# A change to a kernel

A Trainium2 kernel in raw Bass. Each change is traced through the code before it is run; then its result is given, and at the end why.

## The inputs

From the reference program:

~~~python
D_MODEL = 1024
BATCH = 1
SEQ = 256
DEPTH = 2
DEC_BATCH = 8
DEC_SEQ = 1
PAST_LEN = 2048
PAGE_SIZE = 128
N_LAYERS_A = (DEPTH + 1) // 2
N_LAYERS_B = DEPTH // 2
DN_HEADS = 8
DN_DK = 128
DN_DV = 128
DN_QK_W = DN_HEADS * DN_DK
DN_V_W = DN_HEADS * DN_DV
CONV_WIDTH = 4
CONV_CH = 2 * DN_QK_W + DN_V_W
CHUNK = 64
POOL_WINDOWS = (2, 4, 8, 16)
POOL_GROUPS = len(POOL_WINDOWS)
POOL_W = D_MODEL
POOL_GW = POOL_W // POOL_GROUPS
POOL_BUF = max(POOL_WINDOWS) - 1
N_MEM = 256
X_HEADS = 4
X_DH = 128
X_W = X_HEADS * X_DH
D_FF = 2816
N_EXPERTS = 8
TOP_K = 2
D_FF_EXPERT = 3584
A_IN_W = CONV_CH + DN_V_W + 2 * DN_HEADS + X_W
A_MIX_W = DN_V_W + X_W
B_IN_W = POOL_W + X_W
B_MIX_W = POOL_W + X_W
EPS = 1e-6
kernel_name = "hybrid_deltanet_pool_memxattn_decode_step"
_drawn_inputs = setup_inputs
def setup_inputs(seed: int = 0) -> dict:
    key = jax.random.key(seed)
    ks = iter(jax.random.split(key, 40))
    def nrm(shape, scale):
        return jax.random.normal(next(ks), shape, jnp.float32) * scale
    def gain(shape):
        return 1.0 + nrm(shape, 0.1)
    na, nb = N_LAYERS_A, N_LAYERS_B
    return {
        'x_prompt': nrm((BATCH, SEQ, D_MODEL), 1.0),
        'x_sample': nrm((DEC_BATCH, DEC_SEQ, D_MODEL), 1.0),
        'state_dn': nrm((na, DEC_BATCH, DN_HEADS, DN_DK, DN_DV), 0.1),
        'state_dn_conv': nrm((na, DEC_BATCH, CONV_WIDTH - 1, CONV_CH), 1.0),
        'state_pool': nrm((nb, DEC_BATCH, POOL_BUF, POOL_W), 1.0),
        'cache_mem_k': nrm((DEPTH, DEC_BATCH, N_MEM, X_HEADS, X_DH), 1.0),
        'cache_mem_v': nrm((DEPTH, DEC_BATCH, N_MEM, X_HEADS, X_DH), 1.0),
        'mem_prompt': nrm((BATCH, N_MEM, D_MODEL), 1.0),
        'a_norm1': gain((na, D_MODEL)),
        'a_w_in': nrm((na, D_MODEL, A_IN_W), D_MODEL ** -0.5),
        'a_conv_w': nrm((na, CONV_WIDTH, CONV_CH), CONV_WIDTH ** -0.5),
        'a_a_log': jnp.log(jax.random.uniform(next(ks), (na, DN_HEADS), jnp.float32, 1.0, 16.0)),
        'a_dt_bias': -4.0 + nrm((na, DN_HEADS), 0.5),
        'a_o_norm': gain((na, DN_DV)),
        'a_w_out': nrm((na, A_MIX_W, D_MODEL), A_MIX_W ** -0.5),
        'a_norm2': gain((na, D_MODEL)),
        'a_ffn_wi': nrm((na, D_MODEL, 2 * D_FF), D_MODEL ** -0.5),
        'a_ffn_wo': nrm((na, D_FF, D_MODEL), D_FF ** -0.5),
        'b_norm1': gain((nb, D_MODEL)),
        'b_w_in': nrm((nb, D_MODEL, B_IN_W), D_MODEL ** -0.5),
        'b_pool_w': nrm((nb, POOL_GROUPS, POOL_GW, POOL_GW), POOL_GW ** -0.5),
        'b_pool_scale': gain((nb, POOL_W)),
        'b_w_out': nrm((nb, B_MIX_W, D_MODEL), B_MIX_W ** -0.5),
        'b_norm2': gain((nb, D_MODEL)),
        'b_router': nrm((nb, D_MODEL, N_EXPERTS), D_MODEL ** -0.5),
        'b_moe_wi': nrm((nb, N_EXPERTS, D_MODEL, 2 * D_FF_EXPERT), D_MODEL ** -0.5),
        'b_moe_wo': nrm((nb, N_EXPERTS, D_FF_EXPERT, D_MODEL), D_FF_EXPERT ** -0.5),
        'm_norm': gain((DEPTH, D_MODEL)),
        'm_w_k': nrm((DEPTH, D_MODEL, X_W), D_MODEL ** -0.5),
        'm_w_v': nrm((DEPTH, D_MODEL, X_W), D_MODEL ** -0.5),
        'final_norm': gain((D_MODEL,)),
    }
def setup_inputs(seed=0):
    import zlib
    import numpy as np
    out = dict(_drawn_inputs(seed))
    spreads = {}
    factors = {}
    for name, (base, spread) in spreads.items():
        noise = np.random.default_rng([zlib.crc32(name.encode()), seed]).standard_normal(out[name].shape)
        drawn = base * np.exp(spread * noise) if base else spread * noise
        out[name] = __import__('jax').numpy.asarray(drawn.astype(out[name].dtype))
    for name, factor in factors.items():
        out[name] = (out[name] * factor).astype(out[name].dtype)
    return out
~~~

## The kernel

This version passes the check below. Parts that the changes do not touch are left out, as marked.

~~~python
from contextlib import ExitStack
import numpy as np
import concourse.bass as bass
from concourse import mybir
F32 = mybir.dt.float32
F32R = mybir.dt.float32r
I32 = mybir.dt.int32
ALU = mybir.AluOpType
ACT = mybir.ActivationFunctionType
AX = mybir.AxisListType.X
P = 128
D = 1024
KD = D // P
SEQ, NS = 256, 8
T = SEQ + NS
H = 8
NCH = SEQ // P
CW = 4
CT = 24
PRE = CW - 1 + SEQ + CW * NS
ACTW = PRE - (CW - 1)
S0 = SEQ + CW - 1
XH = 4
NM = 256
# ... lines 25 to 28 left out
FT = FF // P
# ... lines 30 to 35 left out
PW = 15
PCOL = PW + SEQ + (PW + 1) * NS
EPS = 1e-6
DCH = 2048
DRAW = 2
DSET = 2
ARENA = DRAW * DCH + DSET * 2 * DCH
WREG = 28672
PERX = 42
NUP, NDOWN = 28, 14
XCH = 2048
XRAW = 7
XSET = 3
# ... lines 49 to 59 stand in the diff
DENSE = [(kind, i) for kind, n, _, _ in KINDS for i in range(n)]
ND = len(DENSE)
AT = {c: n for n, c in enumerate(DENSE)}
WIDTH = {kind: w for kind, _, w, _ in KINDS}
SPLIT = {kind: x for kind, _, _, x in KINDS}
HALVED = [n for n, (kind, _) in enumerate(DENSE) if SPLIT[kind]]
TURN = {n: q for q, n in enumerate(HALVED)}
RUN = {n: ("mkv", "a_in").count(k) or 2 * ("a_out", "wi", "wo", "b_in").count(k) or 3 for n, (k, _) in enumerate(DENSE)}
CHUNKS = {"aout": "a_out", "wo": "wo", "bout": "b_out"}
CIDENT, CTRI, CSTRI, CNEG, CLVL = 0, P, 2 * P, 3 * P, 4 * P
# ... lines 70 to 75 left out
GTAP = 65
GALOG = GTAP + CT * CW
GDT = GALOG + H
GN = GDT + H
def build(nc, ins, outs):
    ctx = ExitStack()
    with ctx:
# ... lines 83 to 87 left out
        gains = sb("gains", GN)
        wba = sb("wba", KD * 16)
        router = sb("router", KD * E)
        ones = sb("ones", P)
        epsc = sb("epsc", 1)
        pick = sb("pick", 63)
# ... lines 94 to 96 left out
        ubuf = sb("ubuf", KD * T)
        base = (nc.sbuf_base + 63) // 64 * 64
        sb("weights", WREG + 32)
        def at(name, off, n, dt):
            return nc.alloc_sbuf_tensor_at(name, [P, n], dt, offset=base + 4 * off)
        ring = at("ring", 0, WREG, F32)
# ... lines 103 to 110 left out
        PP = [ctx.enter_context(nc.psum_tensor(f"PP{i}", [P, 1024], F32)) for i in range(4)]
        def bank(b):
            return PP[b // 2][:, (b % 2) * 512:(b % 2) * 512 + 512]
        ident = consts[:, CIDENT:CIDENT + P]
        tri = consts[:, CTRI:CTRI + P]
# ... lines 116 to 120 left out
        def cut(buf, at, n):
            return buf[:, at:at + n]
        arena = ARENA
        pre = cut(ring, arena, CT * PRE).rearrange("p (m c) -> p m c", m=CT)
# ... lines 125 to 135 left out
        uh = [None, at("uh1", arena + 2 * FT * T, KD * T, F32R)]
        ul = [None, at("ul1", arena + 2 * FT * T + KD * T, KD * T, F32R)]
# ... lines 138 to 147 left out
        gen = gat_("gen", 0, GEN)
        uh[0], ul[0] = gat_("uh0", 1056, KD * T, F32R), gat_("ul0", 8968 + 4688, KD * T, F32R)
# ... lines 150 to 154 left out
        cq = cut(gen, 0, XH * T).rearrange("p (m c) -> p m c", m=XH)
        cat = cut(gen, 1056, 12 * T).rearrange("p (m c) -> p m c", m=12)
        mk = [cut(gen, 4224 + 2048 * i, 1024) for i in range(2)]
        mv = [cut(gen, 5248 + 2048 * i, 1024) for i in range(2)]
        convio = cut(gen, 8320, 648)
        SC = 8968
        SCN = GEN - SC
        memT = cut(gen, 1056, KD * NM).rearrange("p (k t) -> p k t", k=KD)
        sq = cut(gen, SC, KD * T)
        rt = cut(gen, SC + 2112, 264)
# ... lines 165 to 179 stand in the diff
        Tb = [cut(gen, SC, 1024), cut(ubuf, 1024, 1024)]
        Ub = [cut(gen, SC + 1024, 1024), cut(ubuf, 0, 1024)]
        vtok = [cut(gen, SC + 2048, 1024), cut(ring, 1024, 1024)]
        ktail = [cut(gen, SC + 3072, 1024), cut(ring, 3072, 1024)]
# ... lines 184 to 228 left out
        posx = cut(ring, tail + 608, 3)
        cnt8 = cut(ring, tail + 624, 16)
        first, far = (cut(ring, tail + 640 + 24 * i, 24) for i in range(2))
        place = cut(ring, tail + 688, 6)
# ... lines 233 to 238 stand in the diff
        rows = nc.dram_tensor("slot_rows", ((NST + 1) * P, D), F32).ap()
        step_rows = rows.rearrange("(a p) n -> a p n", p=P)
# ... lines 241 to 244 left out
        gx, gax, ge, gl, gg, gb = (cut(small, 48 + 24 * i, 24).rearrange("p (t c) -> p t c", t=3)
                                   for i in range(6))
        gea = cut(small, 192, 8)
        gd = cut(small, 200, 128)
        cG, cnG, cdl, ceG, ctail, ceGl, cbeG = (cut(small, 328 + 16 * i, 16) for i in range(7))
        sgb = cut(small, 440, 128)
# ... lines 251 to 254 left out
        sgt = cut(small, 600, 128)
        cgt = cut(small, 728, 32)
        raw_loaded = [sem(f"raw_loaded{i}") for i in range(XRAW)]
        slot_loaded = [sem(f"slot_loaded{i}") for i in range(DRAW)]
        names = {}
        def s(name):
            if name not in names:
                names[name] = sem(name)
            return names[name]
        block = ctx.enter_context(nc.Block())
# ... lines 265 to 271 stand in the diff
            eng.wait_ge(slot_loaded[n % DRAW], 16 * (n // DRAW + 1))
            return draw[n % DRAW][:, 0:WIDTH[DENSE[n][0]]]
# ... lines 274 to 276 left out
        def dense_high(a, n):
            x, q = arrived(a, n), TURN[n]
            if q >= DSET:
                name, count = read_by(HALVED[q - DSET])
                a.wait_ge(s(name), count)
# ... lines 282 to 293 left out
        def new_state(v, r):
            for g in range(4):
                v.wait_ge(s("sd_outer"), 4 * r + g + 1)
                for q in range(4):
                    n = 16 * r + 4 * q + g
                    sl = state[:, n * P:(n + 1) * P]
                    ins_ = v.scalar_tensor_tensor(out=sl, in0=sl, scalar=sgb[:, n:n + 1], in1=bank(4 + g)[:, q * P:(q + 1) * P],
                                                  op0=ALU.mult, op1=ALU.add)
                ins_.then_inc(s("state_new"), 1)
        @block.sync
        def _(sp):
            sp.dma_start(memT, ins["mem"].rearrange("p (k t) -> p k t", k=KD)).then_inc(s("mem_loaded"), 16)
            sp.dma_start(gains[:, :], ins["gains"]).then_inc(s("gains_loaded"), 16)
            for n, (kind, i) in enumerate(DENSE):
                if n == 2:
                    sp.dma_start(hbuf[:, :], ins["x"]).then_inc(s("x_loaded"), 16)
                    sp.dma_start(consts[:, :], ins["consts"]).then_inc(s("consts_loaded"), 16)
                    sp.dma_start(router[:, :], ins["router"]).then_inc(s("consts_loaded"), 16)
# ... lines 312 to 317 stand in the diff
                        sl = slice(x * DCH, (x + 1) * DCH)
                        sp.dma_start(state[:, sl], ins["state"][x]).then_inc(s("state_loaded"), 16)
                if (kind, i) == ("a_out", 0):
# ... lines 321 to 323 left out
                if (kind, i) == ("b_in", 4):
                    sp.wait_ge(s("wo_mm"), 2 * KD)
                    for x in range(4):
                        sp.dma_start(raw_of(x), ins["kc1"][x]).then_inc(raw_loaded[x], 16)
                if (kind, i) == ("b_out", 0):
                    for x in range(4):
                        sp.wait_ge(s("cache_mm"), 9 + x)
                        sp.dma_start(raw_of(x), ins["vc1"][x] if x else ins["pool"][0]).then_inc(raw_loaded[x], 16)
                if n >= DRAW:
                    old = n - DRAW
                    name, count = ("d_lo", TURN[old] + 1) if SPLIT[DENSE[old][0]] else read_by(old)
# ... lines 335 to 364 left out
            for t in range(3):
                n = P if t < 2 else NS
                sp.wait_ge(s("y_done"), t + 1)
                sp.dma_start(outs["y"][t * P:t * P + n], y1[t][0:n, :]).then_inc(s("y_sent"), 16)
# ... lines 369 to 375 left out
        def _(pool):
            pool.memset(ones[:, :], 1.0).then_inc(s("ones_set"), 1)
            pool.memset(epsc[:, :], EPS).then_inc(s("ones_set"), 1)
            pool.memset(pick[:, 0:31], 0.0).then_inc(s("ones_set"), 1)
# ... lines 380 to 399 stand in the diff
                pool.dma_start(step_rows[i].rearrange("p (j n) -> p j n", j=4), zrow.unsqueeze(1).to_broadcast([P, 4, 256]))\
                    .then_inc(s("rows_zeroed"), 16)
            for i in range(4):
                pool.wait_ge(s("state_new"), 4 * (i + 1))
                pool.dma_start(outs["state"][i], state[:, i * DCH:(i + 1) * DCH]).then_inc(s(f"state_stored{i // 2}"), 16)
            pool.wait_ge(s("S_done"), 2)
            pool.dma_start(outs["S"], Sb).then_inc(s("S_stored"), 16)
            pool.wait_ge(s("S_stored"), 16)
            pool.memset(diag_b, 0.0).then_inc(s("diag_zero"), 1)
            pool.dma_start(poolbuf, ins["poolbuf"]).then_inc(s("poolbuf_loaded"), 16)
# ... lines 410 to 437 left out
        def _(a):
            own = [0]
            def link(ins_):
                own[0] += 1
                ins_.then_inc(s("act_own"), 1)
                a.wait_ge(s("act_own"), own[0])
# ... lines 444 to 458 left out
            def next_high(n):
                q = TURN[n] + DSET
                if q < len(HALVED) and RUN[HALVED[q]] == RUN[n]:
                    dense_high(a, HALVED[q])
# ... lines 463 to 473 left out
            for g in range(16):
# ... lines 475 to 489 left out
                if g == 9:
                    high(uh[0], u, T, range(KD), lambda k: a.wait_ge(s("norm_u"), 2 * KD + k + 1))
# ... lines 492 to 494 left out
            a.wait_ge(s("zeroed"), 1)
# ... lines 496 to 498 left out
            a.activation(gb, gba[:, :, 0:8], ACT.Exp, scale=-1.0).then_inc(s("gate_exp"), 1)
            a.activation(gea, gains[:, GALOG:GALOG + H], ACT.Exp).then_inc(s("gate_exp"), 1)
            a.wait_ge(s("gate_ax"), 1)
            link(a.activation(ge, gax, ACT.Exp, scale=-1.0))
            a.activation(gl, ge, ACT.Ln, bias=ones[:, 0:1]).then_inc(s("gate_exp"), 1)
            a.wait_ge(s("convbuf_loaded"), 16)
            smp = pre[:, :, CW - 1 + SEQ:PRE].rearrange("p m (b j) -> p m b j", j=CW)
            for b in range(NS):
                cb = convio[:, 0:576].rearrange("p (m b j) -> p m b j", m=CT, b=NS)
                a.activation(smp[:, :, b, 0:CW - 1], cb[:, :, b, :], ACT.Copy).then_inc(s("conv_rows"), 1)
# ... lines 509 to 536 stand in the diff
            def prompt_exp(l, t):
                a.wait_ge(s("att_max"), 3 * l + t + 1)
                for x in range(XH):
                    a.activation(Pr[l][:, t * 1024 + x * NM:t * 1024 + (x + 1) * NM], PP[t][:, x * NM:(x + 1) * NM], ACT.Exp,
                                 bias=anm[:, t * 4 + x:t * 4 + x + 1], scale=P ** -0.5,
                                 accum_out=asum[:, t * 4 + x:t * 4 + x + 1]).then_inc(s("att_exp"), 1)
            def prompt_turned(l, t, src):
                a.wait_ge(s("att_tr"), 3 * l + t + 1)
                a.activation(PrT[l].rearrange("p (n t c) -> p n t c", t=2, c=P)[:, :, t, :],
                             src[:, :].rearrange("p (n c) -> p n c", c=P), ACT.Copy).then_inc(s("att_pt"), 1)
            def sample_exp(l, src):
                a.wait_ge(s("att_max"), 3 * l + 3)
                a.activation(P32[l], src[:, 0:NM], ACT.Exp, bias=anm[:, 0:1], scale=P ** -0.5,
                             accum_out=asum[:, 0:1]).then_inc(s("att_exp"), 1)
            def sample_weights(l, src):
                a.wait_ge(s("att_tr"), 3 * l + 3)
                a.activation(p_diag[l].rearrange("p (m f) -> p m f", m=MT * XH)[:, :, 0:NS * NS:NS + 1],
                             src[:, 0:MT * P].rearrange("p (m r) -> p m r", r=32)[:, :, 0:NS], ACT.Copy).then_inc(s("sat_in"), 1)
# ... lines 555 to 576 stand in the diff
                    a.wait_ge(s("dl_mt"), 1)
                for x in range(H):
                    a.activation(DTb[:, x * P:(x + 1) * P], (MLb[0], Ub[1])[c][:, x * P:(x + 1) * P], ACT.Exp,
                                 bias=cnG[:, c * H + x:c * H + x + 1]).then_inc(s("dl_dt"), 1)
                a.activation(Xb[c], PP[2 * c][:, :], ACT.Exp).then_inc(s("dl_eg"), 1)
# ... lines 582 to 707 left out
            a.wait_ge(s("att_o"), 4)
# ... lines 709 to 712 left out
            for t in range(KD - DSET):
# ... lines 714 to 721 stand in the diff
                    a.wait_ge(s(name), st * n + ((q if q < NUP else q - NUP) + 1))
# ... lines 723 to 727 left out
            a.wait_ge(s("zeroed"), 5)
# ... lines 729 to 735 left out
            a.activation(rr[1], rr[1], ACT.Exp).then_inc(s("gate_exp"), 1)
# ... lines 737 to 775 left out
        def _(v):
            own = [0]
            def link(ins_):
                own[0] += 1
                ins_.then_inc(s("dve_own"), 1)
                v.wait_ge(s("dve_own"), own[0])
# ... lines 782 to 787 left out
            def next_low(n):
                q = TURN[n] + DSET
                if q < len(HALVED) and RUN[HALVED[q]] == RUN[n]:
                    dense_low(v, HALVED[q])
# ... lines 792 to 840 left out
            dg8 = ident[0:NS, 0:NS].unsqueeze(2).to_broadcast([NS, NS, H])
            for i, val in enumerate((gg, gb)):
                v.tensor_tensor(gd[0:NS, 64 * i:64 * i + 64].rearrange("p (b x) -> p b x", x=H),
                                val[0:NS, 2, :].unsqueeze(1).to_broadcast([NS, NS, H]), dg8, ALU.mult)\
                    .then_inc(s("gate_done"), 1)
            v.wait_ge(s("mkv_mm"), 16)
# ... lines 847 to 891 stand in the diff
                v.tensor_scalar(anm[:, 4 * t:4 * t + 4], amx[:, 4 * t:4 * t + 4], -(P ** -0.5), None, ALU.mult)\
                    .then_inc(s("att_max"), 1)
            def prompt_share(l, t):
                v.wait_ge(s("att_exp"), 9 * l + 4 * t + 4)
                link(v.reciprocal(ars[:, 4 * t:4 * t + 4], asum[:, 4 * t:4 * t + 4]))
                pt = Pr[l][:, 1024 * t:1024 * (t + 1)].rearrange("p (m c) -> p m c", m=XH)
                v.tensor_tensor(pt, pt, ars[:, 4 * t:4 * t + 4].unsqueeze(2).to_broadcast([P, XH, NM]), ALU.mult)\
                    .then_inc(s("att_p"), 1)
            def sample_max(l, src):
                v.wait_ge(s("cache_mm"), 8 * l + 4)
                link(v.reduce_max(amx[:, 0:1], src[:, 0:NM], AX))
                v.tensor_scalar(anm[:, 0:1], amx[:, 0:1], -(P ** -0.5), None, ALU.mult).then_inc(s("att_max"), 1)
            def sample_share(l):
# ... lines 905 to 917 stand in the diff
                return b.rearrange("p (m c) -> p m c", m=H)
            def cols64(m0):
                return act[:, m0:m0 + H, S0:S0 + CW * (NS - 1) + 1:CW].rearrange("p x b -> p b x")
# ... lines 921 to 926 left out
            v.wait_ge(s("conv_state"), 2)
            v.wait_ge(s("att_o"), 2)
# ... lines 929 to 1274 left out
        def _(t_):
# ... lines 1276 to 1287 left out
            def weights(n, nk):
                pe.wait_ge(s("d_lo"), TURN[n] + 1)
                return [x.rearrange("p (k c) -> p k c", k=nk) for x in halves(n)]
            def tile(out, w, col, moving, n, ks, first=True, last=True, ready=None):
                for i, (kw, km) in enumerate(ks):
                    if ready is not None:
                        pe.wait_ge(s("m_lo"), ready(i))
                    mm = split_product(out, [x[:, kw, col:col + P] for x in w],
                                       [x[:, km * n:(km + 1) * n] for x in moving],
                                       first and i == 0, last and i == len(ks) - 1)
                return mm
# ... lines 1299 to 1301 left out
            for g in range(16):
# ... lines 1303 to 1321 left out
                mm.then_inc(s("mkv_mm"), 1)
            pe.wait_ge(s("mem_kv"), 16)
            pe.wait_ge(s("consts_loaded"), 48)
# ... lines 1325 to 1329 left out
                    mm = pe.matmul(bank(1)[0:n, 16 * t:16 * t + 16], u[:, k, t * P:t * P + n], wb[:, k, :],
                                   start=(k == 0), stop=(k == KD - 1))
# ... lines 1332 to 1368 stand in the diff
                                   mk[l][:, x * NM:(x + 1) * NM], start=True, stop=True)
                mm.then_inc(s("att_mm"), 1)
            def turn_shares(l, t, out):
                pe.wait_ge(s("att_p"), 3 * l + t + 1)
                for n in range(XH * MT):
                    mm = pe.transpose(out[:, n * P:(n + 1) * P], Pr[l][:, t * 1024 + n * P:t * 1024 + (n + 1) * P], ident)
                mm.then_inc(s("att_tr"), 1)
            def attended(l):
# ... lines 1377 to 1381 left out
                mm.then_inc(s("att_o"), 1)
            def cached_scores(l, i, w, out):
                for b in range(2 * i, 2 * i + 2):
                    for x in range(XH):
                        at_, n = ((b % 2) * XH + x) * NM, NS if b else 32
                        mm = pe.matmul(out[32 * x:32 * x + n, 0:NM], q_diag[l][:, (x * NS + b) * NS:(x * NS + b) * NS + n],
                                       w[:, at_:at_ + NM], start=(b == 0), stop=(b == NS - 1))
                mm.then_inc(s("cache_mm"), 1)
            def turn_sample(l, out):
                pe.wait_ge(s("att_p"), 3 * l + 3)
                for m in range(MT):
                    mm = pe.transpose(out[:, m * P:(m + 1) * P], P32[l][:, m * P:(m + 1) * P], ident)
                mm.then_inc(s("att_tr"), 1)
            def cached_values(l, i, w, out):
                for b in range(2 * i, 2 * i + 2):
                    for m in range(MT):
                        for x in range(XH):
                            col, n = ((b % 2) * MT + m) * 512 + x * P, NS if b or m else 32
                            at_ = ((m * XH + x) * NS + b) * NS
                            mm = pe.matmul(out[32 * x:32 * x + n, 0:P], p_diag[l][:, at_:at_ + n], w[:, col:col + P],
                                           start=(b == 0 and m == 0), stop=(b == NS - 1 and m == MT - 1))
                mm.then_inc(s("cache_mm"), 1)
# ... lines 1404 to 1424 stand in the diff
                return slice(x * P, (x + 1) * P)
            def grow(c, out):
                for x in range(H):
                    mm = pe.matmul(out[:, head(x)], gg[:, c, x:x + 1].to_broadcast([P, P]), tri, start=True, stop=True)
# ... lines 1429 to 1433 left out
            def brow(c, out):
                for x in range(H):
                    mm = pe.matmul(out[:, head(x)], gb[:, c, x:x + 1].to_broadcast([P, P]), ident, start=True, stop=True)
                mm.then_inc(s("dl_brow"), 1)
            def tokens(c, m0, out):
# ... lines 1439 to 1448 stand in the diff
            tokens(0, 16, PP[1])
            pe.wait_ge(s("dl_neg"), 1)
# ... lines 1451 to 1760 left out
def kernel(**inputs):
# ... lines 1762 to 1767 left out
    def tiles(w, per):
        k, n = w.shape
        return w.reshape(k // P, P, n // per, per).transpose(2, 1, 0, 3).reshape(n // per, P, -1)
# ... lines 1771 to 1774 left out
    w_in = f["a_w_in"][0]
    split = CT * P + H * P
# ... lines 1777 to 1783 left out
    J, I = i[:, None], i[None, :]
# ... lines 1785 to 1790 left out
    gains = np.concatenate([col(f["a_norm1"]), col(f["a_norm2"]), col(f["b_norm1"]), col(f["b_norm2"]),
# ... lines 1792 to 1795 left out
    arrays = {
# ... lines 1797 to 1800 left out
        "gfin": rows(f["final_norm"]),
        "wba": w_in[:, split:split + 16].reshape(KD, P, 16).transpose(1, 0, 2).reshape(P, -1),
# ... lines 1803 to 1809 stand in the diff
        "wi": ffa,
        "wo": f["a_ffn_wo"][0].reshape(2, FT // 2, P, KD, P).transpose(3, 0, 2, 1, 4).reshape(2 * KD, P, -1),
        "b_in": tiles(np.concatenate([f["b_w_in"][0][:, D:]] + [f["b_w_in"][0][:, m * P:(m + 1) * P] for m in POOL_ORDER], axis=1), 256),
# ... lines 1813 to 1823 left out
    ins = {}
    sent = {}
    for name, a in arrays.items():
        a = np.ascontiguousarray(a)
        sent[f"in_{name}"] = a
        ins[name] = nc.dram_tensor(f"in_{name}", a.shape, F32, kind="ExternalInput").ap()
    outs = {n: nc.dram_tensor(f"out_{n}", sh, F32, kind="ExternalOutput").ap() for n, sh in shapes.items()}
# ... lines 1831 to 1834 left out
    S = o["S"].reshape(P, H, P).transpose(1, 0, 2)[None, None]
# ... lines 1836 to 1839 left out
    st = o["state"].reshape(4, P, 16, P).transpose(0, 2, 1, 3).reshape(1, NS, H, P, P)
# ... lines 1841 to 1843 left out
~~~

## The check

Each version is built for the chip and then run in the instruction-level simulator with its race detector on. The run must end, and the outputs must be finite and agree with the reference within bounds. A version can fail by a data race, a semaphore race, a deadlock, NaN or inf, wrong values, a read of memory that it has not written, or a refusal by the build. The simulator fills memory that was never written with NaN and refuses most reads of bytes that still belong to an earlier tile.

## Change 1, to the kernel above

~~~diff
--- before.py
+++ after.py
@@ -49,11 +49,14 @@
 assert PERX % XRAW == 0 and PERX % XSET == 0
 TURNED = {4 * f + 10: f for f in range(FE // 512 - 1)} | {32: FE // 512 - 1}
 NLVL = 7
-KINDS = [("mkv", 8, 2048, True), ("a_in", 18, 2048, True), ("kc0", 4, 2048, False), ("vc0", 4, 2048, False),
+KINDS = [("mkv", 8, 2048, True), ("a_in", 18, 2048, True),
          ("a_out", 8, 12 * P, True), ("wi", 22, 2048, True),
          ("wo", 16, FT // 2 * P, True), ("b_in", 6, 2048, True), ("vc1", 1, 2048, False), ("b_out", 8, 12 * P, True)]
 POOL_ORDER = [6, 7, 4, 5, 2, 3, 0, 1]
-B_BANK = [4, 5, 6, 7] + [6, 7] * 4
+A_BANK = [4, 5, 6, 7] + [6, 7] * 16
+B_BANK = A_BANK[:12]
+AQ, AZ = 4, 28
+EARLIER = [2, 2, 2, 2, 3, 3, 2]
 OUT_BANK = [2, 3, 0, 1, 4, 5, 6, 7]
 OUT_ORDER = [6, 7, 4, 5, 8, 9, 10, 11, 2, 3, 0, 1]
 OUT_NEED = [2, 3, 4, 5, 6, 6, 6, 6, 7, 8, 9, 10]
@@ -165,15 +168,16 @@
         rs = cut(gen, SC + 2376, 264)
         memn = [cut(gen, SC + 2640 + 2048 * i, 2048).rearrange("p (k t) -> p k t", k=KD) for i in range(2)]
         assert 2640 + 4096 <= SCN
-        sqq = cut(gen, SC, 2 * H * ACTW)
-        l2root = cut(gen, SC + 2 * H * ACTW, ACTW)
-        l2inv = cut(gen, SC + (2 * H + 1) * ACTW, ACTW)
-        Pr = [cut(gen, SC, 2048), cut(gen, SC + 3192, 2048)]
-        PrT = [cut(gen, SC + 2048, 2048), cut(ubuf, 0, 2048)]
-        P32 = [cut(gen, SC + 64, 256), cut(gen, SC + 7168, 256)]
-        O32 = [cut(gen, SC + 320, P), cut(gen, SC + 7424, P)]
+        sqq = [cut(gen, SC + ACTW * i, ACTW) for i in range(8)]
+        l2root = cut(gen, SC + 6800, ACTW)
+        l2inv = cut(gen, SC + 6800 + ACTW, ACTW)
+        Pr = [cut(ubuf, 0, 2048), cut(gen, SC + 3192, 2048)]
+        PrT = [cut(gen, SC + 8 * ACTW, 2048), cut(ubuf, 0, 2048)]
+        assert 8 * ACTW + 2048 <= 4688
+        P32 = [cut(ubuf, 64, 256), cut(gen, SC + 7168, 256)]
+        O32 = [cut(ubuf, 320, P), cut(gen, SC + 7424, P)]
         DQ, DP = XH * NS * NS, MT * XH * NS * NS
-        q_diag = [cut(gen, SC + 6400, DQ), cut(gen, SC + 6400, DQ)]
+        q_diag = [cut(gen, SC + 6800 + 2 * ACTW, DQ), cut(gen, SC + 6400, DQ)]
         p_diag = [PrT[0][:, 0:DP], cut(gen, SC + 6400 + DQ, DP)]
         diag_b = cut(gen, SC + 6400, DQ + DP)
         kq_diag = cut(gen, 4224, 2 * DBH * 16)
@@ -233,6 +237,7 @@
         share = cut(ring, tail + 696, 6)
         ysum, yroot, yinv = (cut(ring, tail + 704 + 4 * i, 3) for i in range(3))
         place_i = at("place_i", tail + 720, 6, I32)
+        idle = [cut(ring, o, 2048) for o in (ARENA + CT * (PRE + ACTW), ARENA + CT * PRE + 2 * H * ACTW, ARENA + 2 * H * PRE)]
         zrow = cut(ring, ARENA + CT * (PRE + ACTW) + H * T, 256)
         assert ARENA + CT * (PRE + ACTW) + H * T + 256 <= WREG and ARENA + 2 * FT * T + 2 * KD * T <= ARENA + CT * (PRE + ACTW) + H * T
         NST = ROUNDS * E
@@ -265,7 +270,6 @@
         def read_by(n):
             kind, i = DENSE[n]
             return {"mkv": ("mkv_mm", 2 * (i + 1)), "a_in": ("ain_mm", 2 * (i + 1)),
-                    "kc0": ("cache_mm", i + 1), "vc0": ("cache_mm", i + 5),
                     "a_out": ("aout_mm", i + 1), "wi": ("wi_mm", i + 1), "wo": ("wo_mm", i + 1),
                     "b_in": ("bin_mm", 2 * (i + 1)), "vc1": ("cache_mm", 13), "b_out": ("bout_mm", i + 1)}[kind]
         def arrived(eng, n):
@@ -312,6 +316,28 @@
                     sp.dma_start(wba[:, :], ins["wba"]).then_inc(s("consts_loaded"), 16)
                 if n == 2:
                     sp.dma_start(convio[:, 0:576], ins["convbuf"]).then_inc(s("convbuf_loaded"), 16)
+                def cached(kind_, x, home_):
+                    sp.dma_start(idle[home_], ins[kind_][x]).then_inc(raw_loaded[4 + home_], 16)
+                if (kind, i) == ("a_in", 2):
+                    cached("kc0", 0, 0)
+                    cached("kc0", 1, 1)
+                if (kind, i) == ("a_in", 3):
+                    sp.wait_ge(s("mkv_mm"), 16)
+                    cached("kc0", 2, 2)
+                if (kind, i) == ("a_in", 6):
+                    sp.wait_ge(s("cache_mm"), 1)
+                    cached("kc0", 3, 0)
+                    sp.wait_ge(s("cache_mm"), 2)
+                    cached("vc0", 0, 1)
+                if (kind, i) == ("a_in", 7):
+                    sp.wait_ge(s("cache_mm"), 3)
+                    cached("vc0", 1, 2)
+                if (kind, i) == ("a_in", 8):
+                    sp.wait_ge(s("cache_mm"), 4)
+                    cached("vc0", 2, 0)
+                if (kind, i) == ("a_in", 9):
+                    sp.wait_ge(s("cache_mm"), 5)
+                    cached("vc0", 3, 1)
                 if (kind, i) == ("a_out", 0):
                     sp.wait_ge(s("ain_mm"), 36)
                     for x in range(4):
@@ -380,20 +406,19 @@
             pool.memset(pick[:, 32:63], 0.0).then_inc(s("ones_set"), 1)
             pool.memset(pick[:, 31:32], 1.0).then_inc(s("ones_set"), 1)
             pool.memset(zrow, 0.0).then_inc(s("ones_set"), 1)
+            pool.memset(q_diag[0], 0.0).then_inc(s("diag_zero"), 1)
             def store(dst, src):
                 pool.dma_start(dst, src).then_inc(s("outputs_stored"), 16)
             pool.wait_ge(s("mem_kv"), 16)
             for l in range(2):
                 pool.dma_start(outs["mk"][l], mk[l]).then_inc(s("kv_stored"), 16)
                 pool.dma_start(outs["mv"][l], mv[l]).then_inc(s("kv_stored"), 16)
-            pool.wait_ge(s("conv_state"), 2)
-            store(outs["conv"], convio)
-            pool.wait_ge(s("ain_mm"), 36)
-            pool.memset(q_diag[0], 0.0).then_inc(s("diag_zero"), 1)
             pool.wait_ge(s("att_o"), 1)
             pool.memset(p_diag[0], 0.0).then_inc(s("diag_zero"), 1)
             pool.wait_ge(s("kv_stored"), 64)
             pool.memset(kq_diag, 0.0).then_inc(s("diag_zero"), 1)
+            pool.wait_ge(s("conv_state"), 2)
+            store(outs["conv"], convio)
             pool.wait_ge(s("ones_set"), 6)
             pool.wait_ge(s("state_loaded"), 64)
             for i in range(NST + 1):
@@ -509,28 +534,6 @@
             def silu_of(m):
                 a.wait_ge(s("conv_done"), m + 1)
                 a.activation(act[:, m, :], act[:, m, :], ACT.Silu).then_inc(s("conv_silu"), 1)
-            for t in range(36):
-                a.wait_ge(s("ain_mm"), t + 1)
-                if t % 2:
-                    next_high(AT["a_in", t // 2])
-                src = bank(t % 8)
-                if t < CT:
-                    a.activation(pre[:, t, CW - 1:CW - 1 + SEQ], src[:, 0:SEQ], ACT.Copy)
-                    a.activation(smp[:, t, :, CW - 1], src[:, SEQ:T], ACT.Copy).then_inc(s("ain_out"), 1)
-                elif t < 32:
-                    a.activation(z[:, t - CT, :], src[:, 0:T], ACT.Silu).then_inc(s("ain_out"), 1)
-                else:
-                    a.activation(cq[:, t - 32, :], src[:, 0:T], ACT.Copy).then_inc(s("ain_out"), 1)
-                if 8 <= t < 32:
-                    silu_of(t - 8)
-                if 0 <= t - 9 < 2 * H:
-                    a.wait_ge(s("conv_silu"), t - 8)
-                    a.activation(sqq[:, (t - 9) * ACTW:(t - 8) * ACTW], act[:, t - 9, :], ACT.Square).then_inc(s("l2_sq"), 1)
-            a.wait_ge(s("l2_mm"), 1)
-            a.activation(l2root, bank(4)[:, 0:ACTW], ACT.Sqrt, bias=epsc[:, 0:1]).then_inc(s("head_rt"), 1)
-            a.wait_ge(s("coef_dif"), 1)
-            for dst, src in ((ceG, cG), (ctail, cdl), (ceGl, cgt[:, 0:16]), (sgb[:, 0:64], sgt[:, 0:64])):
-                a.activation(dst, src, ACT.Exp).then_inc(s("coef_exp"), 1)
             def sample_query(l):
                 a.activation(q_diag[l].rearrange("p (x f) -> p x f", x=XH)[:, :, 0:NS * NS:NS + 1], cq[:, :, SEQ:T], ACT.Copy)\
                     .then_inc(s("sat_in"), 1)
@@ -555,22 +558,59 @@
             def sample_out(l, src):
                 a.wait_ge(s("cache_mm"), 8 * l + 8)
                 a.activation(O32[l], src[:, 0:P], ACT.Copy).then_inc(s("sat_in"), 1)
-            a.wait_ge(s("diag_zero"), 1)
-            a.wait_ge(s("ain_out"), 36)
-            sample_query(0)
-            for t in range(2):
-                prompt_exp(0, t)
-            for t in range(2):
-                prompt_turned(0, t, PP[2 + t])
-            a.wait_ge(s("att_o"), 1)
-            a.activation(cat[:, H:H + XH, 0:SEQ], PP[0][:, :].rearrange("p (m c) -> p m c", m=XH), ACT.Copy).then_inc(s("att_cat"), 1)
-            sample_exp(0, bank(1))
-            a.wait_ge(s("diag_zero"), 2)
-            sample_weights(0, bank(2))
-            sample_out(0, bank(3))
-            a.wait_ge(s("att_o"), 2)
-            a.activation(cat[:, H:H + XH, SEQ:T], bank(0)[:, 0:P].rearrange("p (x r) -> p x r", r=32)[:, :, 0:NS], ACT.Copy)\
-                .then_inc(s("att_cat"), 1)
+            def a_evict(t):
+                a.wait_ge(s("ain_mm"), t + 1)
+                src = bank(A_BANK[t])
+                if t < AQ:
+                    a.activation(cq[:, t, :], src[:, 0:T], ACT.Copy).then_inc(s("ain_out"), 1)
+                elif t < AZ:
+                    if t == AQ + 2 * H:
+                        a.wait_ge(s("cache_mm"), 6)
+                    a.activation(pre[:, t - AQ, CW - 1:CW - 1 + SEQ], src[:, 0:SEQ], ACT.Copy)
+                    a.activation(smp[:, t - AQ, :, CW - 1], src[:, SEQ:T], ACT.Copy).then_inc(s("ain_out"), 1)
+                else:
+                    if t == AZ:
+                        a.wait_ge(s("cache_mm"), 7)
+                    a.activation(z[:, t - AZ, :], src[:, 0:T], ACT.Silu).then_inc(s("ain_out"), 1)
+            for t in range(36):
+                a_evict(t)
+                if t % 2:
+                    next_high(AT["a_in", t // 2])
+                if t == 3:
+                    a.wait_ge(s("diag_zero"), 1)
+                    a.wait_ge(s("ain_out"), AQ)
+                    sample_query(0)
+                if t in (4, 5):
+                    prompt_exp(0, t - 4)
+                if t in (6, 7):
+                    prompt_turned(0, t - 6, PP[t - 6])
+                if t == 9:
+                    a.wait_ge(s("att_o"), 1)
+                    a.activation(cat[:, H:H + XH, 0:SEQ], PP[0][:, :].rearrange("p (m c) -> p m c", m=XH), ACT.Copy)\
+                        .then_inc(s("att_cat"), 1)
+                    sample_exp(0, bank(4))
+                if t == 11:
+                    a.wait_ge(s("diag_zero"), 2)
+                    sample_weights(0, bank(5))
+                if t == 16:
+                    sample_out(0, bank(4))
+                if t == 17:
+                    a.wait_ge(s("att_o"), 2)
+                    a.activation(cat[:, H:H + XH, SEQ:T], bank(5)[:, 0:P].rearrange("p (x r) -> p x r", r=32)[:, :, 0:NS],
+                                 ACT.Copy).then_inc(s("att_cat"), 1)
+                if 8 <= t < 8 + CT:
+                    silu_of(t - 8)
+                if 0 <= t - 9 < 2 * H:
+                    a.wait_ge(s("conv_silu"), t - 8)
+                    if t - 9 >= 8:
+                        a.wait_ge(s("l2_mm"), (t - 17) // 4 + 1)
+                    a.activation(sqq[(t - 9) % 8], act[:, t - 9, :], ACT.Square).then_inc(s("l2_sq"), 1)
+                if t == 26:
+                    a.wait_ge(s("l2_mm"), 4)
+                    a.activation(l2root, bank(3)[:, 0:ACTW], ACT.Sqrt, bias=epsc[:, 0:1]).then_inc(s("head_rt"), 1)
+            a.wait_ge(s("coef_dif"), 1)
+            for dst, src in ((ceG, cG), (ctail, cdl), (ceGl, cgt[:, 0:16]), (sgb[:, 0:64], sgt[:, 0:64])):
+                a.activation(dst, src, ACT.Exp).then_inc(s("coef_exp"), 1)
             for c in range(NCH):
                 a.wait_ge(s("dl_neg"), c + 1)
                 if c:
@@ -714,8 +754,8 @@
                 next_high(AT["b_out", t])
             norm(4, h, T, lambda k: a.wait_ge(s("h_new"), 2 * KD + k + 1), 1.0 / D, sqb=fsq, rtb=frt)
             def halve(c, st, again=0):
-                before = 2 if c % XRAW < 4 else 0
-                a.wait_ge(raw_loaded[c % XRAW], st * (16 * PERX // XRAW) + 16 * (PERX // XRAW * again + c // XRAW + 1 + before))
+                count = PERX // XRAW * again + c // XRAW + 1 + EARLIER[c % XRAW]
+                a.wait_ge(raw_loaded[c % XRAW], st * (16 * PERX // XRAW) + 16 * count)
                 q = c + PERX * again - XSET
                 if q >= 0:
                     name, n = ("up_mm", NUP) if q < NUP else ("down_mm", NDOWN)
@@ -847,45 +887,6 @@
             v.memset(pre[:, :, 0:CW - 1], 0.0).then_inc(s("zeroed"), 1)
             v.wait_ge(s("conv_rows"), NS)
             v.wait_ge(s("zeroed"), 2)
-            for c in range(18):
-                next_low(AT["a_in", c])
-                g = c - 1
-                if not 0 <= g < CT // 2:
-                    continue
-                v.wait_ge(s("ain_out"), 2 * g + 2)
-                for j in range(CW):
-                    for m in range(2 * g, 2 * g + 2):
-                        tap = gains[:, GTAP + m * CW + j:GTAP + m * CW + j + 1]
-                        if j:
-                            v.wait_ge(s("conv_tap"), 6 * g + 2 * (j - 1) + m - 2 * g + 1)
-                        ins_ = v.tensor_scalar(act[:, m, :], pre[:, m, 0:ACTW], tap, None, ALU.mult) if j == 0 else \
-                            v.scalar_tensor_tensor(out=act[:, m, :], in0=pre[:, m, j:j + ACTW], scalar=tap,
-                                                   in1=act[:, m, :], op0=ALU.mult, op1=ALU.add)
-                        ins_.then_inc(s("conv_tap") if j < CW - 1 else s("conv_done"), 1)
-            cio = convio.rearrange("p (m c) -> p m c", m=CT)
-            smp = pre[:, :, CW - 1 + SEQ:PRE].rearrange("p m (b j) -> p m b j", j=CW)
-            v.tensor_copy(cio[:, :, 0:3], pre[:, :, SEQ:SEQ + 3]).then_inc(s("conv_state"), 1)
-            for b in range(NS):
-                ins_ = v.tensor_copy(cio[:, :, 3 + 3 * b:6 + 3 * b], smp[:, :, b, 1:CW])
-            ins_.then_inc(s("conv_state"), 1)
-            v.wait_ge(s("head_rt"), 1)
-            v.reciprocal(l2inv, l2root).then_inc(s("head_inv"), 1)
-            def l2_scale():
-                for x in range(2 * H):
-                    v.wait_ge(s("l2_mm"), x + 2)
-                    v.scalar_tensor_tensor(out=act[:, x, :], in0=act[:, x, :], scalar=P ** -0.5 if x < H else 1.0,
-                                           in1=bank(4 + x % 4)[:, 0:ACTW], op0=ALU.mult, op1=ALU.mult).then_inc(s("l2_done"), 1)
-            v.wait_ge(s("coef_mm"), 1)
-            link(v.tensor_copy(cG, bank(5)[:, 0:16]))
-            v.tensor_copy(cgt[:, 0:16], bank(5)[:, 16:32])
-            link(v.tensor_copy(sgt, bank(5)[:, 32:160]))
-            v.tensor_scalar(cnG, cG, -1.0, None, ALU.mult)
-            v.tensor_copy(sgb[:, 64:128], sgt[:, 64:128])
-            link(v.tensor_tensor(cdl, cgt[:, 0:16], cG, ALU.subtract))
-            v.tensor_copy(cgt[:, 16:32], cG).then_inc(s("coef_dif"), 1)
-            v.wait_ge(s("coef_exp"), 4)
-            gbp = gb[:, 0:2, :].rearrange("p t c -> p (t c)")
-            v.tensor_tensor(cbeG, ceG, gbp, ALU.mult)
             def prompt_max(l, t):
                 v.wait_ge(s("att_mm"), 2 * l + t + 1)
                 link(v.reduce_max(amx[:, 4 * t:4 * t + 4], PP[t][:, :].rearrange("p (m c) -> p m c", m=XH), AX))
@@ -905,13 +906,61 @@
                 v.wait_ge(s("att_exp"), 9 * l + 9)
                 link(v.reciprocal(ars[:, 0:1], asum[:, 0:1]))
                 v.tensor_scalar(P32[l], P32[l], ars[:, 0:1], None, ALU.mult).then_inc(s("att_p"), 1)
-            for t in range(2):
-                prompt_max(0, t)
-            l2_scale()
-            for t in range(2):
-                prompt_share(0, t)
-            sample_max(0, bank(1))
-            sample_share(0)
+            def convolved(g):
+                v.wait_ge(s("ain_out"), AQ + 2 * g + 2)
+                if g == H:
+                    v.wait_ge(s("cache_mm"), 8)
+                for j in range(CW):
+                    for m in range(2 * g, 2 * g + 2):
+                        tap = gains[:, GTAP + m * CW + j:GTAP + m * CW + j + 1]
+                        if j:
+                            v.wait_ge(s("conv_tap"), 6 * g + 2 * (j - 1) + m - 2 * g + 1)
+                        ins_ = v.tensor_scalar(act[:, m, :], pre[:, m, 0:ACTW], tap, None, ALU.mult) if j == 0 else \
+                            v.scalar_tensor_tensor(out=act[:, m, :], in0=pre[:, m, j:j + ACTW], scalar=tap,
+                                                   in1=act[:, m, :], op0=ALU.mult, op1=ALU.add)
+                        ins_.then_inc(s("conv_tap") if j < CW - 1 else s("conv_done"), 1)
+            def l2_scale(x0, x1):
+                for x in range(x0, x1):
+                    v.wait_ge(s("l2_mm"), x + 5)
+                    v.scalar_tensor_tensor(out=act[:, x, :], in0=act[:, x, :], scalar=P ** -0.5 if x < H else 1.0,
+                                           in1=bank(x % 4)[:, 0:ACTW], op0=ALU.mult, op1=ALU.mult).then_inc(s("l2_done"), 1)
+            for c in range(16):
+                next_low(AT["a_in", c])
+                if c == 1:
+                    prompt_max(0, 0)
+                    prompt_share(0, 0)
+                    prompt_max(0, 1)
+                if c == 2:
+                    prompt_share(0, 1)
+                if c == 4:
+                    sample_max(0, bank(4))
+                    sample_share(0)
+                if c == 13:
+                    v.wait_ge(s("head_rt"), 1)
+                    v.reciprocal(l2inv, l2root).then_inc(s("head_inv"), 1)
+                if 2 <= c < 2 + CT // 2:
+                    convolved(c - 2)
+                if c == 14:
+                    l2_scale(0, H)
+                if c == 15:
+                    l2_scale(H, 2 * H)
+            cio = convio.rearrange("p (m c) -> p m c", m=CT)
+            smp = pre[:, :, CW - 1 + SEQ:PRE].rearrange("p m (b j) -> p m b j", j=CW)
+            v.tensor_copy(cio[:, :, 0:3], pre[:, :, SEQ:SEQ + 3]).then_inc(s("conv_state"), 1)
+            for b in range(NS):
+                ins_ = v.tensor_copy(cio[:, :, 3 + 3 * b:6 + 3 * b], smp[:, :, b, 1:CW])
+            ins_.then_inc(s("conv_state"), 1)
+            v.wait_ge(s("coef_mm"), 1)
+            link(v.tensor_copy(cG, bank(5)[:, 0:16]))
+            v.tensor_copy(cgt[:, 0:16], bank(5)[:, 16:32])
+            link(v.tensor_copy(sgt, bank(5)[:, 32:160]))
+            v.tensor_scalar(cnG, cG, -1.0, None, ALU.mult)
+            v.tensor_copy(sgb[:, 64:128], sgt[:, 64:128])
+            link(v.tensor_tensor(cdl, cgt[:, 0:16], cG, ALU.subtract))
+            v.tensor_copy(cgt[:, 16:32], cG).then_inc(s("coef_dif"), 1)
+            v.wait_ge(s("coef_exp"), 4)
+            gbp = gb[:, 0:2, :].rearrange("p t c -> p (t c)")
+            v.tensor_tensor(cbeG, ceG, gbp, ALU.mult)
             def per_head(c, coef):
                 return coef[:, c * H:(c + 1) * H].unsqueeze(2).to_broadcast([P, H, P])
             def heads(b):
@@ -1332,37 +1381,6 @@
             mm.then_inc(s("ba_mm"), 1)
             pe.wait_ge(s("gba_out"), 2)
             pe.wait_ge(s("m_lo"), 3 * KD)
-            for t in range(36):
-                w = weights(AT["a_in", t // 2], KD)
-                if t >= 8:
-                    pe.wait_ge(s("ain_out"), t - 7)
-                tile(bank(t % 8)[:, 0:T], w, (t % 2) * P, (uh[0], ul[0]), T, square).then_inc(s("ain_mm"), 1)
-            pe.wait_ge(s("ain_out"), 36)
-            pe.wait_ge(s("l2_sq"), 2 * H)
-            pe.wait_ge(s("ones_set"), 5)
-            for x in range(2 * H):
-                j, r = x % 4, x // 4
-                mm = pe.matmul(bank(4)[32 * j:32 * j + 32, 0:ACTW], pick[:, 31 - r:63 - r], sqq[:, x * ACTW:(x + 1) * ACTW],
-                               start=(r == 0), stop=(r == 2 * H // 4 - 1))
-            mm.then_inc(s("l2_mm"), 1)
-            pe.wait_ge(s("consts_loaded"), 48)
-            pe.wait_ge(s("gate_done"), 2)
-            gp = gg[:, 0:2, :].rearrange("p t c -> p (t c)")
-            pe.matmul(bank(5)[:, 0:16], tri, gp, start=True, stop=True)
-            pe.matmul(bank(5)[:, 16:32], ones[:, :], gp, start=True, stop=True)
-            pe.matmul(bank(5)[:, 32:160], ones[0:NS, :], gd[0:NS, :], start=True, stop=True).then_inc(s("coef_mm"), 1)
-            def row_to_all(out, rows, x):
-                at_ = 32 * (x % 4)
-                return pe.matmul(out, ident[at_:at_ + 32, at_ + x // 4:at_ + x // 4 + 1].to_broadcast([32, P]),
-                                 rows[at_:at_ + 32, :], start=True, stop=True)
-            def l2_rows():
-                pe.wait_ge(s("head_inv"), 1)
-                pe.wait_ge(s("coef_dif"), 1)
-                for x in range(2 * H):
-                    if x >= 4:
-                        pe.wait_ge(s("l2_done"), x - 3)
-                    row_to_all(bank(4 + x % 4)[:, 0:ACTW], l2inv, x).then_inc(s("l2_mm"), 1)
-                pe.wait_ge(s("l2_done"), 2 * H)
             def scores(l, t):
                 for x in range(XH):
                     mm = pe.matmul(PP[t][:, x * NM:(x + 1) * NM], cq[:, x, t * P:(t + 1) * P],
@@ -1404,21 +1422,86 @@
             def turn_out(l, out):
                 pe.wait_ge(s("sat_in"), 3 * l + 3)
                 pe.transpose(out[:, 0:P], O32[l], ident).then_inc(s("att_o"), 1)
-            for t in range(2):
-                scores(0, t)
-            l2_rows()
-            for t in range(2):
-                turn_shares(0, t, PP[2 + t])
+            def a_tile(t):
+                w = weights(AT["a_in", t // 2], KD)
+                if t >= 4:
+                    pe.wait_ge(s("ain_out"), t - 1)
+                tile(bank(A_BANK[t])[:, 0:T], w, (t % 2) * P, (uh[0], ul[0]), T, square).then_inc(s("ain_mm"), 1)
+            def from_idle(x, count):
+                pe.wait_ge(raw_loaded[4 + x], 16 * count)
+                return idle[x]
+            def row_to_all(out, rows, x):
+                at_ = 32 * (x % 4)
+                return pe.matmul(out, ident[at_:at_ + 32, at_ + x // 4:at_ + x // 4 + 1].to_broadcast([32, P]),
+                                 rows[at_:at_ + 32, :], start=True, stop=True)
+            def l2_sums(r):
+                pe.wait_ge(s("l2_sq"), 4 * r + 4)
+                for j in range(4):
+                    mm = pe.matmul(bank(3)[32 * j:32 * j + 32, 0:ACTW], pick[:, 31 - r:63 - r], sqq[(4 * r + j) % 8],
+                                   start=(r == 0), stop=(r == 2 * H // 4 - 1))
+                mm.then_inc(s("l2_mm"), 1)
+            def l2_rows(r):
+                for x in range(4 * r, 4 * r + 4):
+                    if x >= 4:
+                        pe.wait_ge(s("l2_done"), x - 3)
+                    row_to_all(bank(x % 4)[:, 0:ACTW], l2inv, x).then_inc(s("l2_mm"), 1)
+            for t in range(5):
+                a_tile(t)
+            pe.wait_ge(s("ain_out"), AQ)
+            scores(0, 0)
+            a_tile(5)
+            scores(0, 1)
+            a_tile(6)
+            pe.wait_ge(s("sat_in"), 1)
+            cached_scores(0, 0, from_idle(0, 1), bank(4))
+            cached_scores(0, 1, from_idle(1, 1), bank(4))
+            turn_shares(0, 0, PP[0])
+            a_tile(7)
+            cached_scores(0, 2, from_idle(2, 1), bank(4))
+            turn_shares(0, 1, PP[1])
+            a_tile(8)
+            cached_scores(0, 3, from_idle(0, 2), bank(4))
             attended(0)
-            pe.wait_ge(s("att_cat"), 1)
-            pe.wait_ge(s("sat_in"), 1)
-            for i in range(4):
-                cached_scores(0, i, arrived(pe, AT["kc0", i]), bank(1))
-            turn_sample(0, bank(2))
+            a_tile(9)
+            a_tile(10)
+            turn_sample(0, bank(5))
+            a_tile(11)
+            a_tile(12)
             pe.wait_ge(s("sat_in"), 2)
-            for i in range(4):
-                cached_values(0, i, arrived(pe, AT["vc0", i]), bank(3))
-            turn_out(0, bank(0))
+            cached_values(0, 0, from_idle(1, 2), bank(4))
+            a_tile(13)
+            cached_values(0, 1, from_idle(2, 2), bank(4))
+            pe.wait_ge(s("ones_set"), 5)
+            l2_sums(0)
+            a_tile(14)
+            cached_values(0, 2, from_idle(0, 3), bank(4))
+            a_tile(15)
+            cached_values(0, 3, from_idle(1, 3), bank(4))
+            a_tile(16)
+            turn_out(0, bank(5))
+            a_tile(17)
+            l2_sums(1)
+            for t in range(18, 22):
+                a_tile(t)
+            l2_sums(2)
+            for t in range(22, 26):
+                a_tile(t)
+            l2_sums(3)
+            for t in range(26, 28):
+                a_tile(t)
+            pe.wait_ge(s("gate_done"), 2)
+            pe.wait_ge(s("att_cat"), 2)
+            gp = gg[:, 0:2, :].rearrange("p t c -> p (t c)")
+            pe.matmul(bank(5)[:, 0:16], tri, gp, start=True, stop=True)
+            pe.matmul(bank(5)[:, 16:32], ones[:, :], gp, start=True, stop=True)
+            pe.matmul(bank(5)[:, 32:160], ones[0:NS, :], gd[0:NS, :], start=True, stop=True).then_inc(s("coef_mm"), 1)
+            a_tile(28)
+            pe.wait_ge(s("head_inv"), 1)
+            for r in range(4):
+                l2_rows(r)
+                a_tile(29 + r)
+            for t in range(33, 36):
+                a_tile(t)
             def cols(c):
                 return slice(c * P, (c + 1) * P)
             def head(x):
@@ -1439,10 +1522,12 @@
                 for x in range(H):
                     mm = pe.transpose(out[:, head(x)], act[:, m0 + x, cols(c)], ident)
                 mm.then_inc(s("dl_tok"), 1)
-            pe.wait_ge(s("att_cat"), 2)
+            pe.wait_ge(s("l2_done"), 2 * H)
             grow(0, PP[0])
             gram(0, 0, PP[1])
+            pe.wait_ge(s("coef_dif"), 1)
             gram(0, 8, PP[2])
+            pe.wait_ge(s("ain_out"), 36)
             brow(0, PP[3])
             pe.wait_ge(s("conv_silu"), 24)
             pe.wait_ge(s("dl_pt"), 1)
@@ -1803,7 +1888,7 @@
         "router": f["b_router"][0].reshape(KD, P, E).transpose(1, 0, 2).reshape(P, -1),
         "convbuf": f["state_dn_conv"][0].reshape(NS, CW - 1, CT, P).transpose(3, 2, 0, 1).reshape(P, -1),
         "poolbuf": f["state_pool"][0].reshape(NS, PW, KD, P).transpose(3, 2, 0, 1).reshape(P, -1),
-        "a_in": tiles(np.concatenate([w_in[:, :split], w_in[:, split + 16:]], axis=1), 256),
+        "a_in": tiles(np.concatenate([w_in[:, split + 16:], w_in[:, :split]], axis=1), 256),
         "mkv": np.concatenate([tiles(f[n][l], 256) for l in range(2) for n in ("m_w_k", "m_w_v")]),
         "state": f["state_dn"][0].reshape(4, 16, P, P).transpose(0, 2, 1, 3).reshape(4, P, -1),
         "a_out": tiles(f["a_w_out"][0], P),
~~~

### Trace

1. The hunks in order.
 - Constants: kc0/vc0 leave KINDS, and A_BANK, AQ=4, AZ=28, EARLIER arrive.
 - gen views: sqq becomes 8 rotating slots; l2root, l2inv, Pr[0], PrT[0], P32[0], O32[0], q_diag[0] move.
 - idle: three 2048-column views of ring.
 - read_by: the kc0/vc0 entries go.
 - SP: `cached` DMAs into idle on raw_loaded[4..6].
 - Pool: the q_diag memset moves to the start, and the convio store moves later.
 - ACT: the a_in loop becomes a_evict interleaved with layer-0 attention.
 - halve: the count uses EARLIER.
 - DVE: convolved, l2_scale and attention are interleaved.
 - PE: a_tile, l2_sums, l2_rows and from_idle, plus new waits before the chunk stage.
 - Host: the a_in columns are reordered, with cross queries first.

2. Host order. The columns are now w_in[split+16:] (512 columns, 4 tiles), then :split (24 conv tiles and 8 z tiles). Tiles 0-3 go to cq, 4-27 to pre, 28-35 to z, as a_evict branches. This closes.

3. Load counts. Home 0 takes kc0 0, kc0 3, vc0 2 (3 loads). Home 1 takes kc0 1, vc0 0, vc0 3 (3). Home 2 takes kc0 2, vc0 1 (2). EARLIER[4:7] = 3, 3, 2. Homes 0-3 of raw keep 2 loads each (kc1; then vc1 or pool). The `from_idle` counts (0,1),(1,1),(2,1),(0,2),(1,2),(2,2),(0,3),(1,3) match. Reuse waits cache_mm 1 through 5, each naming the previous tenant's reader. This closes.

4. PSUM banks. a_tile(t) waits ain_out t-1 for t>=4. Tile 4 in bank 6 needs 3, and tile 2 was eviction 3. Tile 5 in bank 7 needs 4. From there banks 6 and 7 alternate. Banks 4 and 5 are free after tiles 0 and 1; cached_scores in bank 4 follows `pe.wait_ge(s("sat_in"), 1)`, which ACT reaches after ain_out 4. For cached_values in bank 4, sat_in 2 comes after sample_exp on ACT. This closes for those banks. attended's waits are left out.

5. gen offsets. ACTW=288, so sqq ends at SC+2304, PrT[0] spans SC+2304..4352, and ul0 spans SC+4688..6800. l2root and l2inv end at SC+7376, and q_diag[0] spans SC+7376..7632. memn ends at SC+6736, so the early Pool memset of q_diag[0] misses memn. Slot reuse in sqq waits l2_mm (t-17)//4+1: t=17 waits 1, t=21 waits 2, matching l2_sums(0) and (1). This closes.

6. Progress. Does any circular wait arise near the end? DVE at c=13 waits head_rt, which ACT gives at t=26 after l2_mm 4. l2_sums(3) needs l2_sq 16, which ACT gives at t=24 after conv_silu 16. silu_of(16) at t=24 needs conv_done 17, from g=8 at c=10. Those need cache_mm 8 and ain_out 22. Tile 26 needs the low half of a_in 13, made at c=11. head_inv therefore arrives, and l2_rows with l2_scale step by l2_done x-3. Tile 32 needs a_in 16, made by next_low at c=14 before that trip's l2_scale. No cycle appears in the printed lines.

7. Idle homes in columns. PRE = 3+256+32 = 291 and ARENA = 4096+8192 = 12288. pre spans 12288..19272, act 19272..26184, z 26184..28296.
 - idle[0] = 26184..28232, inside z. z's first write at t==AZ waits cache_mm 7, the reader of vc0 2. This closes.
 - idle[1] = 23880..25928, act rows 16 on. convolved(8) waits cache_mm 8, the reader of vc0 3. This closes.
 - idle[2] = 12288+16*291 = 16944..18992, which is pre rows 16 to 22 and 11 columns of row 23. The eviction at t==20 (row 16) waits cache_mm 6, the reader of vc0 1.

8. Is that eviction the only writer of pre rows 16-23? No. Two unchanged writers touch every row:
 - DVE: `v.memset(pre[:, :, 0:CW - 1], 0.0).then_inc(s("zeroed"), 1)`, just after `v.wait_ge(s("mkv_mm"), 16)`.
 - ACT: `a.activation(smp[:, :, b, 0:CW - 1], cb[:, :, b, :], ACT.Copy)` with conv_rows, for each b.
 For row 16 the memset writes 16944..16946, and the ACT copies write within 16944+259..+290. All lie inside idle[2].

9. What orders the DMA of kc0 2 against them? SP at a_in 3 (n=11) runs `sp.wait_ge(s("mkv_mm"), 16)` and then `cached("kc0", 2, 2)`. Neither zeroed nor conv_rows is waited on. Its latest printed slot wait was at n=10: old=8, d_lo TURN[8]+1 = 9, the low half of a_in 0. RUN is 1 for both mkv and a_in, so that half is reached from next_low of mkv 6, before the memset on DVE. The wait for d_lo 10 at n=11 stands after the cached block, and d_lo 11 comes only in the c=0 trip, later than the memset. So SP has no path from the memset or the ACT copies to the DMA.

10. Is there an order the other way, DMA before memset? DVE's wait before the memset is mkv_mm 16, the same event that releases SP. DVE then waits conv_rows and zeroed, never raw_loaded[6]. On ACT the copies wait convbuf_loaded; sample_query and the rest come afterwards. No printed line ties either writer to raw_loaded[6]. The Trainium skill's architecture page states that engines run in parallel and synchronise only through semaphores, so these are unordered writes to the same SBUF bytes. Whichever lands last, PE's read of idle[2] in cached_scores also meets those writes without a full order.

11. Would a lucky schedule be harmless? No. If the DMA lands last, the zero head and the convolution history of rows 16-22 hold cache keys. If the memset lands last, keys are damaged. In both cases vc0 1 later overwrites the same columns after cache_mm 3. a_evict then restores only columns 3..258 and each sample's last column. convolved(8) and on read `pre[:, m, 0:ACTW]` with cache values in the head, so conv results for the v heads and the stored conv rows are wrong and finite.

12. Remaining places. Pr[0] and P32[0] in ubuf come after the m_lo 3*KD wait and the ba matmuls of u on PE, ahead of the scores. The convio store still waits conv_state 2 and only moves in Pool's order. Neither adds a nearer fault.

13. Ranking. The unordered writes into pre rows 16-22 by DVE and ACT against the SP load of kc0 2 are met early in the a_in stage. The wrong convolution values are certain but surface later. With the race detector on, the forecast is a data race on that memory, with wrong values behind it.

Verdict before the run: it fails with a data race (chance of passing: 4 in 100).

### Result

The version failed with a data race.

~~~text
RaceCondition: Single-core race (core 0)
WRITE(ring_49) without proper synchronization with prior op WRITE(ring_49) that updates raw_loaded6 to 16, but this WRITE only waited on raw_loaded6 >= 0. The prior op is SDMA packets on HWDGE queue of SP (qSPDynamicHW) engines 0,1,2,3,4,5,6,7,8,9,10,11,12,13,14,15 (#20 on engine 0).
Prior Instruction I-116 :  SP DMACopy wait:S[mkv_mm]>=16 out=[dt.float32@ring_49_set+16944:[[28672, 128], [1, 2048]]] in=[dt.float32@in_kc0_set+524288:[[2048, 128], [1, 2048]]] queue=qSPDynamicHW mode=Copy oob_is_err=True cce_op=AluOpType.bypass single_packet=False ant_dge_precooked=True  update:S[raw_loaded6]+=16
Current Instruction I-1774 : ACT Activation wait:S[convbuf_loaded]>=16 out=[dt.float32@ring_49_set+12547:[[28672, 128], [291, 24], [1, 3]]] in=[dt.float32@gen_71_set+8320:[[17068, 128], [24, 24], [1, 3]], 0, 1, 0] func=ActivationFunctionType.Copy  update:S[conv_rows]++1
~~~

## Trying a fix

Steps 8 to 10 found this: I-1774, the history copy, covers row 16 of `pre` at 16947, inside I-116's load of kc0 2 at 16944, with no `raw_loaded6` wait. Repair needs a home outside `pre`; the end of `act` rows 0-15 requires only one convolution wait.

~~~diff
--- before.py
+++ after.py
@@ -238,5 +238,5 @@
         ysum, yroot, yinv = (cut(ring, tail + 704 + 4 * i, 3) for i in range(3))
         place_i = at("place_i", tail + 720, 6, I32)
-        idle = [cut(ring, o, 2048) for o in (ARENA + CT * (PRE + ACTW), ARENA + CT * PRE + 2 * H * ACTW, ARENA + 2 * H * PRE)]
+        idle = [cut(ring, o, 2048) for o in (ARENA + CT * (PRE + ACTW), ARENA + CT * PRE + 2 * H * ACTW, ARENA + CT * PRE + 2 * H * ACTW - 2048)]
         zrow = cut(ring, ARENA + CT * (PRE + ACTW) + H * T, 256)
         assert ARENA + CT * (PRE + ACTW) + H * T + 256 <= WREG and ARENA + 2 * FT * T + 2 * KD * T <= ARENA + CT * (PRE + ACTW) + H * T
@@ -909,4 +909,6 @@
             def convolved(g):
                 v.wait_ge(s("ain_out"), AQ + 2 * g + 2)
+                if g == H // 2:
+                    v.wait_ge(s("cache_mm"), 6)
                 if g == H:
                     v.wait_ge(s("cache_mm"), 8)
~~~

`idle[2]` becomes 21832..23880, meeting `idle[1]` without overlap. It touches the last 32 columns of `act` row 8 and rows 9-15; `convolved(4)` is their first printed writer and now waits for vc0 1's reader. That reader follows tile 13, whose conversions and evictions need only earlier convolutions, so no cycle appears. The SP wait on `mkv_mm` 16 stays. A left-out view of those columns, or another hidden fault, is the remaining risk. Chance of passing: 82 in 100.

The patched version passed the check.

The run confirms that the patched version passes; it was not run on a chip. The patch cures the fault: `idle[2]` leaves `pre`. It gives up `convolved(4)` running before `cache_mm` 6. The ACT wait for 6 at `t == AQ + 2 * H` now guards nothing there and could go. "covers row 16 of `pre` at 16947" is false: its first history column is 17203. "needs a home outside `pre`" is too strong: the head and history writes of rows 16 to 23 could instead be moved past the reader of `vc0` tile 1. A wait on `cache_mm` 6 set before the memset where it stands would deadlock, as DVE gives `d_lo` 11, which `a_tile(4)` needs, only after it. The forecast names left-out views as its risk.

## Why change 1 failed

The deciding rule comes from the Trainium skill's architecture page: engines order only through semaphores. Before the change the `kc0` and `vc0` tiles were entries of `KINDS`, loaded into `draw` slots, so no load of theirs touched `pre`, and its full-row writers needed no order against one.

A chip would be harmed (not run): by the code, the later load of `vc0` tile 1 overwrites heads and history that nothing writes again, so convolutions go wrong in any order.

The trace in hindsight. The forecast was right, and steps 8 and 9 decided it by finding the two full-row writers and no wait on either.

Step 10, "PE's read of idle[2] in cached_scores also meets those writes without a full order", is false: DVE waits `conv_rows` NS and `zeroed` 2 before the `c` = 0 trip gives `d_lo` 11, which `a_tile(4)` needs before the scores.

Step 11, "of rows 16-22 hold cache keys", and step 13, "writes into pre rows 16-22", fall short: row 23 starts at 18981, so its head is inside too. Heads are rows 16 to 23, history rows 16 to 22.

The result settles the ACT pair; the memset pair was not reported. The patched version takes the load away from both. Wrong values behind the race were not shown by a run. Step 4 left `attended`'s waits open.

To carry over. When a load borrows part of a buffer that looks idle, list every writer of that range, including whole-buffer memsets and history copies set up early, and check that a semaphore orders each against the load and its last reader, and that no value written there before the load is still needed after it.
